# A change to a kernel

A Trainium2 kernel in raw Bass. Each change is traced through the code before it is run; then its result is given, and at the end why.

## The inputs

From the reference program:

~~~python
D_MODEL = 1024
BATCH = 1
SEQ = 256
DEPTH = 1
CHUNK = 64
Q_BLOCK = 128
SB_HEADS = 8
SB_HEAD_DIM = D_MODEL // SB_HEADS
SB_WIDTH = SB_HEADS * SB_HEAD_DIM
RET_HEADS = 4
RET_KEY_DIM = D_MODEL // RET_HEADS
RET_VAL_DIM = D_MODEL // RET_HEADS
RET_QK_WIDTH = RET_HEADS * RET_KEY_DIM
RET_WIDTH = RET_HEADS * RET_VAL_DIM
ROPE_BASE = 10000.0
EPS = 1e-6
SPLIT_SIZES = (SB_WIDTH, SB_WIDTH, SB_WIDTH, SB_WIDTH,
               RET_QK_WIDTH, RET_QK_WIDTH, RET_WIDTH, RET_WIDTH,
               D_MODEL, D_MODEL)
IN_COLS = sum(SPLIT_SIZES)
SPLIT_POINTS = tuple(int(v) for v in np.cumsum(SPLIT_SIZES)[:-1])
MLA_HEADS = 8
QK_NOPE = 64
QK_ROPE = 32
QK_HEAD = QK_NOPE + QK_ROPE
V_HEAD = 64
Q_LORA = 256
KV_LORA = 128
ROPE_THETA = 10000.0
RWKV_HEADS = 8
RWKV_HEAD = 64
RWKV_DIM = RWKV_HEADS * RWKV_HEAD
DECAY_LORA = 64
AAA_LORA = 64
GATE_LORA = 128
GN_EPS = 64e-5
PEER_HEADS = 8
N_KEYS = 128
N_EXPERTS = N_KEYS * N_KEYS
D_KEY = 256
HALF_KEY = D_KEY // 2
TOPK = 16
def setup_inputs(seed=0):
    out = dict(first_inputs(seed))
    for name, value in second_inputs(seed + 1).items():
        if name != "x":
            out[name + "_2"] = value
    return out
def setup_inputs(seed=0):
    import zlib
    import numpy as np
    out = dict(_drawn_inputs(seed))
    spreads = {}
    factors = {'b_merge': 8.0,
     'sb_q_gain': 8.0,
     'sb_k_gain': 8.0,
     'ret_out_gain': 3.529,
     'norm_mix_2': 5.083,
     'q_a_norm_2': 64.0,
     'w_uq_2': 17.644,
     'kv_a_norm_2': 64.0,
     'q_norm_2': 64.0,
     'k_norm_2': 64.0,
     'w_decay_up_2': 64.0,
     'w_aaa_up_2': 3.545,
     'aaa_base_2': 5.002,
     'k_k_2': 64.0,
     'k_a_2': 7.525,
     'r_k_2': 4.091,
     'ln_x_w_2': 64.0,
     'ln_x_b_2': 200.0,
     'norm_ffn_2': 39.168,
     'w_ukv_2': 5.022,
     'w_o_mla_2': 4.987,
     'decay_base_2': 8.0,
     'w_query_2': 8.0,
     'sub_keys1_2': 8.0,
     'sub_keys2_2': 8.0,
     'expert_down_2': 8.0,
     'expert_up_2': 8.0}
    for name, (base, spread) in spreads.items():
        noise = np.random.default_rng([zlib.crc32(name.encode()), seed]).standard_normal(out[name].shape)
        drawn = base * np.exp(spread * noise) if base else spread * noise
        out[name] = __import__('jax').numpy.asarray(drawn.astype(out[name].dtype))
    for name, factor in factors.items():
        out[name] = (out[name] * factor).astype(out[name].dtype)
    return out
~~~

## The kernel

This version passes the check below. Parts that the changes do not touch are left out, as marked.

~~~python
from contextlib import ExitStack
import numpy as np
import concourse.bass as bass
from concourse import mybir
from concourse.alu_op_type import AluOpType as ALU
F32 = mybir.dt.float32
I32 = mybir.dt.int32
U32 = mybir.dt.uint32
F32R = mybir.dt.float32r
ACT = mybir.ActivationFunctionType
AX = mybir.AxisListType.X
P = 128
S = 256
TT = S // P
D = 1024
KT = D // P
CW = 512
EPS = 1e-6
SB_H, SB_D = 8, 128
RET_H, RET_D, CHUNK = 4, 256, 64
MLA_H, NOPE, ROPE, VH, QH = 8, 64, 32, 64, 96
# ... lines 22 to 29 left out
Q_, K_, V_, G_, RQ, RK, RV, RG, M1, M2 = range(10)
# ... lines 31 to 71 left out
    at, where = 0, {}
# ... lines 73 to 78 left out
        self.used, self.at = [0] * 8, {}
    def use(self, key, b):
        assert key not in self.at, key
        self.at[key] = (b, self.used[b])
# ... lines 83 to 86 left out
        self.eng, self.sem, self.n = eng, sem, 0
    def settle(self, instruction):
        instruction.then_inc(self.sem, 1)
        self.n += 1
        self.eng.wait_ge(self.sem, self.n)
# ... lines 92 to 94 left out
def program(nc, ctx, I, out):
    pe, v, a, g, sp = nc.tensor, nc.vector, nc.scalar, nc.gpsimd, nc.sync
    def sem(name):
        return ctx.enter_context(nc.semaphore(name))
    psum = Banks()
    full = [sem(f"bank{b}_full") for b in range(8)]
    free = [sem(f"bank{b}_free") for b in range(8)]
    v_own, a_own, g_own = Own(v, sem("vector_own")), Own(a, sem("scalar_own")), Own(g, sem("pool_own"))
    tokens_in = [sem("tokens0_in"), sem("tokens1_in")]
    start_in, first_in, merge_in, mod_in = sem("start_in"), sem("first_in"), sem("merge_in"), sem("mod_in")
    second_in, third_in, peer_in = sem("second_in"), sem("third_in"), sem("peer_in")
    x_out, x_in, out_done = sem("x_out"), sem("x_in"), sem("out_done")
# ... lines 107 to 126 stand in the diff
    mod_out = [sem(f"mod_out{j}") for j in range(2)]
    sb_squared, sb_summed, sb_rooted, sb_gated = sem("sb_squared"), sem("sb_summed"), sem("sb_rooted"), sem("sb_gated")
# ... lines 129 to 156 left out
    cursor = [(nc.sbuf_base + 63) // 64 * 64]
    def carve(name, *shape, dt=F32):
        n = int(np.prod(shape)) * 4
        t = nc.alloc_sbuf_tensor_at(name, [P, *shape], dt, offset=cursor[0])
        cursor[0] += (n + 31) // 32 * 32
        assert cursor[0] <= nc.sbuf_usable_end, (name, cursor[0])
        return t.ap()
    bank = [ctx.enter_context(nc.psum_tensor(f"bank{b}", [P, CW], F32)).ap() for b in range(8)]
    def fill(key, b):
        b, n = psum.use(key, b)
        if n:
            pe.wait_ge(free[b], n)
        return bank[b]
    def filled(key):
        return full[psum.at[key][0]]
    def emptied(key):
        return free[psum.at[key][0]]
    def held(eng, key):
        b, n = psum.at[key]
        eng.wait_ge(full[b], n + 1)
        return bank[b]
    def clear(eng, key):
        b, n = psum.at[key]
        eng.wait_ge(free[b], n + 1)
    side_next, block_next = [0], [0]
# ... lines 182 to 184 left out
    ident = carve("ident", P)
    hT_at = cursor[0]
    hT = carve("hT", KT, S)
    hT_flat = hT.rearrange("p k n -> p (k n)")
    slot_at = cursor[0]
    slot = [carve(f"slot{j}", KT * CW) for j in range(2)]
    stat = carve("stat", 192)
# ... lines 192 to 198 stand in the diff
    zeros = carve("zeros", CW)
    persistent_top = cursor[0]
    def table(name):
        src, where = (I["first"], I["first_at"]) if name in I["first_at"] else (I["second"], I["second_at"])
        at, n = where[name]
        return src[:, at:at + n]
    w_in, w_in2, w_ada, mod_dram = I["w_in"][0], I["w_in_2"][0], I["w_ada_2"][0], I["mod_dram"]
# ... lines 206 to 216 left out
    def half_view(h):
        return slot[h // 2 % 2][:, h % 2 * (KT // 2) * CW:(h % 2 + 1) * (KT // 2) * CW].rearrange("p (k n) -> p k n", k=KT // 2)
# ... lines 219 to 231 left out
    P1 = carve("P1", TT, 10, D)
# ... lines 233 to 238 left out
    w_high_at = {h: h % 3 for h in range(40)}
    w_high_at.update({40 + n: (1, 2, 0, 3)[n % 4] for n in range(12)})
    w_low = []
# ... lines 242 to 255 stand in the diff
    ret_T = [carve(f"ret_T{j}", 2, 2, TT * P) for j in range(2)]
    ret_w = [carve(f"ret_w{j}", 3 * P) for j in range(2)]
    cursor[0] = work_top
# ... lines 259 to 265 stand in the diff
    cursor[0] = hT_at
    h_lo = carve("h_lo", KT, S)
# ... lines 268 to 273 left out
    cursor[0] = persistent_top
# ... lines 275 to 293 left out
    kpe = carve("kpe", TT, 1, ROPE)
    tmp = carve("tmp", TT, MLA_H * P)
# ... lines 296 to 307 stand in the diff
    Qv = Qm.rearrange("p t (h d) -> p t h d", h=MLA_H)
    KVv = KVm.rearrange("p t (h d) -> p t h d", h=MLA_H)
# ... lines 310 to 315 left out
    cursor[0] = block2_top
# ... lines 317 to 325 left out
    cursor[0] = mla_weights
    alpha, u0 = carve("alpha", TT, RD), carve("u0", TT, RD)
    cursor[0] = mu_at
# ... lines 329 to 337 left out
    cursor[0] = temps
    AT, BT, D1, D2, XI, YI, T1_ = (carve(n, TT, RH, RN) for n in ("AT", "BT", "D1", "D2", "XI", "YI", "T1_"))
    cursor[0] = temps
# ... lines 341 to 360 left out
    cursor[0] = slot_at + 4 * KT * CW
    up_low = [carve(f"up_low{j}", D) for j in range(4)]
    cursor[0] = hT_at
    hT_low = carve("hT_low", KT, S)
    cursor[0] = lasting_top
# ... lines 366 to 375 left out
    cursor[0] = gelu_at
    A_low = [carve(f"A_low{n}", S) for n in range(N_KEYS)]
    for j, at in enumerate((4 * 4 * D, 5 * 4 * D, 0, 4 * D)):
        cursor[0] = lasting_top + at
# ... lines 380 to 384 left out
    cursor[0] = gelu_at + 4 * KEPT * S
# ... lines 386 to 400 left out
    cursor[0] = gelu_at
# ... lines 402 to 417 left out
        block_next[0] = (b + 1) % 4
        sums = fill(key, b)[:, 0:w.shape[2]]
# ... lines 420 to 423 left out
    def pe_three(o, lhs, lhs_high, rhs, rhs_high, start, stop):
        pe.matmul(o, lhsT=lhs_high.bitcast(F32R), rhs=rhs_high.bitcast(F32R), start=start, stop=False,
                  skip_group_check=True)
        pe.matmul(o, lhsT=lhs_high.bitcast(F32R), rhs=rhs.bitcast(F32R), start=False, stop=False,
                  skip_group_check=True)
        return pe.matmul(o, lhsT=lhs.bitcast(F32R), rhs=rhs_high.bitcast(F32R), start=False, stop=stop,
                         skip_group_check=True)
# ... lines 431 to 444 stand in the diff
                             half == 0 and k == 0, half == 1 and k == KT // 2 - 1)
            if half:
                m.then_inc(filled(key), 1)
            elif t == 1:
                m.then_inc(half_done, 1)
    def pe_block(name, lhs, t, part=0, parts=1):
# ... lines 451 to 453 left out
        w = chunk_view(name)
# ... lines 455 to 466 stand in the diff
        for qk in range(2):
# ... lines 468 to 470 left out
    def pe_sb_score(i, j):
# ... lines 472 to 504 left out
    def pe_ret_weigh(i, j):
# ... lines 506 to 510 left out
        pe.matmul(o[:, RET_D:], lhsT=w[:, T1], rhs=x[1], start=False, stop=True).then_inc(filled(("reto", i, j)), 1)
    def pe_first_block():
        pe.wait_ge(start_in, 48)
        for t in range(TT):
            pe_features("h1", P1[:, :, Q_, :], 0, t)
# ... lines 516 to 522 stand in the diff
                    step(i, 0)
                    step(i, 1)
            for i in range(2):
                step = {2: pe_ret_turn, 3: pe_ret_score, 4: pe_ret_weigh}.get(x - RET[i])
                if step:
                    step(i, 0)
                    step(i, 1)
            if x == 39:
# ... lines 531 to 545 stand in the diff
                    clear(pe, ("oaT", 2 * t))
# ... lines 547 to 591 left out
    def pe_mla():
# ... lines 593 to 601 left out
        for t in range(TT):
# ... lines 603 to 609 stand in the diff
# ... lines 610 to 616 left out
        for i in range(2):
            for q, step in enumerate((None, pe_mla_turn, pe_mla_score, pe_mla_keys)):
# ... lines 619 to 624 stand in the diff
# ... lines 625 to 627 left out
    def pe_rwkv():
        for j, n in ((3, 256), (1, CW), (0, CW), (2, CW)):
            for t in range(TT):
                clear(pe, ("rw", j, 0, t))
                b = side(("shift", j, t))
                at = slice(MLA_IN + j * CW, MLA_IN + j * CW + n)
                m = pe.matmul(b[:, 0:n], lhsT=shift, rhs=P2[:, t, at], start=True, stop=(t == 0))
# ... lines 635 to 640 stand in the diff
            for w in range(2):
                pe.transpose(b[0:64, w * P:(w + 1) * P], x[:, 64 * w:64 * w + 64], ident)
            pe.transpose(b[:, 2 * P:3 * P], x[:, 2 * 64:], ident).then_inc(filled(("ldT", t)), 1)
# ... lines 644 to 896 left out
    def v_rstd(dst, sums, count):
        v.wait_ge(count[0], count[1])
        v_own.settle(v.reciprocal(dst, sums))
    def v_norm(tmp, base, t):
# ... lines 901 to 909 stand in the diff
                clear(v, key)
                v.tensor_tensor(to, to, over_tokens(bias, 4 * k, 4), ALU.add).then_inc(h_biased, 1)
# ... lines 912 to 943 stand in the diff
# ... lines 944 to 946 left out
            v_low(lo[at], b.rearrange("p (k n) -> p k n", k=4), hi[at]).then_inc(emptied((tag, k)), 1)
# ... lines 948 to 999 left out
    def v_project(c, t):
        if c < 16:
            v_take(("in", c, 0, t), P1c[:, t, c * CW:(c + 1) * CW])
# ... lines 1003 to 1009 stand in the diff
    def v_first_block():
        for k, x in enumerate((1.0, EPS, GN_EPS)):
            v.memset(col[:, k:k + 1], x).then_inc(constants_set, 1)
        v.memset(zeros, 0.0).then_inc(zeros_set, 1)
        for t in range(TT):
            v.wait_ge(tokens_in[t], 16)
# ... lines 1016 to 1029 stand in the diff
                    step(i, 0)
                    step(i, 1)
            for i in range(2):
# ... lines 1033 to 1037 left out
                step = {2: v_ret_turn, 3: v_ret_score}.get(q)
                if step:
                    step(i, 0)
                    step(i, 1)
# ... lines 1042 to 1055 stand in the diff
                v.wait_ge(ret_gated, 1)
# ... lines 1057 to 1063 left out
        at = slice(part * CW, (part + 1) * CW)
        key = name
# ... lines 1066 to 1079 left out
    def v_merge():
# ... lines 1081 to 1089 stand in the diff
        v.wait_ge(ret_squared, 1)
# ... lines 1091 to 1125 left out
        clear(v, ("out", 1, 0, 0))
# ... lines 1127 to 1138 stand in the diff
            v_rstd(r, r, (lat_rooted, j + 1))
# ... lines 1140 to 1195 left out
        for t, at in enumerate((slice(0, P), slice(P, 3 * P))):
# ... lines 1197 to 1208 left out
    def v_mla():
# ... lines 1210 to 1221 stand in the diff
        for half in range(2):
# ... lines 1223 to 1235 left out
        for dst, src, f, x, n, at in ((qh, Qv, 0, q_gain[:, 0:NOPE], NOPE, 0), (qh, Qv, 1, q_gain[:, NOPE:], ROPE, NOPE),
                                      (kh, KVv, 2, k_gain[:, 0:NOPE], NOPE, 0)):
# ... lines 1238 to 1248 left out
        v_take(("rw", 2, 0, 0), P2[:, 0, MLA_IN + 2 * CW:MLA_IN + 3 * CW])
# ... lines 1250 to 1260 stand in the diff
    def v_rwkv():
# ... lines 1262 to 1295 left out
        v.wait_ge(keys_decayed, 1)
# ... lines 1297 to 1302 stand in the diff
        for t in range(TT):
# ... lines 1304 to 1373 left out
    def v_mix():
# ... lines 1375 to 1391 left out
        for part in range(2):
# ... lines 1393 to 1398 stand in the diff
            v.tensor_tensor(aside2[:, 0, at], b, gt[:, at], ALU.mult).then_inc(emptied(("out2", c, 0, 0)), 1)
            clear(v, ("out2", c, 0, 0))
            v.tensor_tensor(X[:, 0, at], X[:, 0, at], aside2[:, 0, at], ALU.add).then_inc(x_half, 1)
        v_norm(peer_tmp, 4, 0)
# ... lines 1403 to 1416 stand in the diff
        v_high(hT_high, hT).then_inc(h_high_ready, 1)
# ... lines 1418 to 1432 left out
        sums = cand.rearrange("p o a b -> p o (a b)")
# ... lines 1434 to 1553 left out
    def a_load(dst, src, count):
        a.dma_start(dst, src, allow_slow_non_contiguous=True).then_inc(count, 16)
# ... lines 1556 to 1563 left out
    def a_root(dst, sums, n, eps_col, count):
        a.activation(dst, sums, ACT.Sqrt, bias=col[:, eps_col:eps_col + 1], scale=1.0 / n).then_inc(count, 1)
    def a_squares(tmp, base, t):
        a.activation(tmp[:, t, :], X[:, t, :], ACT.Square, accum_out=stat[:, t:t + 1]).then_inc(squared, 1)
        a.wait_ge(squared, base + t + 1)
# ... lines 1569 to 1578 stand in the diff
        for name, ap in (("cos", cos1), ("sin", sin1)):
# ... lines 1580 to 1587 left out
    def a_sb_squares():
# ... lines 1589 to 1591 left out
        for t in range(TT):
# ... lines 1593 to 1602 stand in the diff
            m = a.activation(sb_e[j], z[:, 0:3 * P], ACT.Abs)
# ... lines 1604 to 1607 left out
        for j in range(2):
            a.activation(sb_e[j], sb_e[j], ACT.Ln, bias=col[:, 0:1]).then_inc(sb_softplus, 1)
# ... lines 1610 to 1612 left out
    def a_ret_turn(i, j):
        b = held(a, ("retT", i, j, 1))
        a.copy(ret_T[j][:, 1, :, :], b.rearrange("p (h n) -> p h n", h=2)).then_inc(emptied(("retT", i, j, 1)), 1)
    def a_ret_weigh(i, j):
        o = held(a, ("reto", i, j))
        h = 2 * i + j
        a.copy(P1[:, :, RQ, h * RET_D:(h + 1) * RET_D], o.rearrange("p (t d) -> p t d", t=TT)
# ... lines 1620 to 1626 stand in the diff
    def a_turn_split(tag, hi):
        for k in range(4):
            b = held(a, (tag, k))
            at = (slice(None), slice(k % 2 * 4, k % 2 * 4 + 4), slice(k // 2 * P, (k // 2 + 1) * P))
            a.copy(hi[at].bitcast(F32R), b.rearrange("p (k n) -> p k n", k=4)).then_inc(turn_high, 1)
    def a_first_block():
        a.wait_ge(constants_set, 3)
        a.activation(cs[:, 0:1], col[:, 0:1], ACT.Sqrt)
# ... lines 1635 to 1650 stand in the diff
                a_take(("in", c, 0, 1), P1c[:, 1, c * CW:(c + 1) * CW])
            for i in range(4):
# ... lines 1653 to 1659 stand in the diff
                step = {2: a_ret_turn, 4: a_ret_weigh}.get(x - RET[i])
# ... lines 1661 to 1663 left out
            if x == 1:
# ... lines 1665 to 1673 stand in the diff
                        clear(a, ("in", c, 0, t))
                a.activation(P1[:, :, G_, :], P1[:, :, G_, :], ACT.Silu).then_inc(sb_gated, 1)
            if x == 33:
# ... lines 1677 to 1679 left out
                a.activation(P1[:, :, RG, :], P1[:, :, RG, :], ACT.Silu).then_inc(ret_gated, 1)
            if x == 28:
                a_merge_loads()
            if x == 36:
# ... lines 1684 to 1689 stand in the diff
        a_split(42)
        a_split(43)
        for t in range(TT):
            for c in range(16, 20):
                clear(a, ("in", c, 0, t))
            a.activation(P1[:, t, M1:M2 + 1, :], P1[:, t, M1:M2 + 1, :], ACT.Sigmoid).then_inc(merge_gated, 1)
# ... lines 1696 to 1717 left out
    def a_second_loads():
# ... lines 1719 to 1728 left out
        a_load(lora[0:64, 1, :], I["w_aaa_up_2"][0], second_in)
# ... lines 1730 to 1736 stand in the diff
        a_load(mu, I["mu_shift_2"][0].partition_broadcast(P), third_in)
# ... lines 1738 to 1752 left out
        for t, at in enumerate((slice(0, P), slice(P, 3 * P))):
# ... lines 1754 to 1829 left out
    def a_states():
# ... lines 1831 to 1838 left out
# ... lines 1839 to 1844 stand in the diff
        a_root(ys, ys, RN, 2, y_rooted)
# ... lines 1846 to 1924 left out
# ... lines 1925 to 1946 stand in the diff
        for j, n in ((3, 256), (1, CW), (0, CW), (2, CW)):
# ... lines 1948 to 1953 left out
            clear(g, ("upto", t))
# ... lines 1955 to 1960 stand in the diff
    def g_experts():
        g.wait_ge(zeroed, 16)
        for c in range(4):
            g.wait_ge(picks_ready, 3 * (c + 1))
            for h in range(PAIRS * c, PAIRS * (c + 1)):
                for t in range(TT):
# ... lines 1967 to 1969 left out
# ... lines 1970 to 1976 stand in the diff
        sp.dma_start(X[:, 0, :], I["x"][0, 0:P, :]).then_inc(tokens_in[0], 16)
        sp.dma_start(ident, table("ident")).then_inc(start_in, 16)
        sp.dma_start(X[:, 1, :], I["x"][0, P:, :]).then_inc(tokens_in[1], 16)
        sp.dma_start(gain1, I["norm_gain"][0].rearrange("(k p) -> p k", p=P),
# ... lines 1981 to 2019 stand in the diff
# ... lines 2020 to 2043 left out
    def s_experts():
# ... lines 2045 to 2052 left out
        for t in range(TT):
            sp.wait_ge(scattered[t][1], 16 * TOPK * PEER_H // 2)
# ... lines 2055 to 2058 left out
            s_up(p)
# ... lines 2060 to 2065 stand in the diff
                at = slice(half * CW, (half + 1) * CW)
                sp.wait_ge(scaled_ready, 2 * t + half + 1)
                sp.dma_start(out[0, t * P:(t + 1) * P, at], scaled[:, t, at]).then_inc(out_done, 16)
        sp.wait_ge(out_done, 16 * 4)
# ... lines 2070 to 2073 left out
def kernel(**inputs):
# ... lines 2075 to 2077 left out
    arrays, I = {}, {}
    def give(name, a):
        arrays[f"in_{name}_dram"] = a
        I[name] = nc.dram_tensor(f"in_{name}_dram", a.shape, mybir.dt.from_np(a.dtype), kind="ExternalInput").ap()
# ... lines 2082 to 2086 left out
    I["x_dram"] = nc.dram_tensor("x_dram", [S, D], F32, kind="Internal").ap()
    I["mod_dram"] = nc.dram_tensor("mod_dram", [1, 6 * D], F32, kind="Internal").ap()
# ... lines 2089 to 2091 left out
~~~

## The check

Each version is built for the chip and then run in the instruction-level simulator with its race detector on. The run must end, and the outputs must be finite and agree with the reference within bounds. A version can fail by a data race, a semaphore race, a deadlock, NaN or inf, wrong values, a read of memory that it has not written, or a refusal by the build. The simulator fills memory that was never written with NaN and refuses most reads of bytes that still belong to an earlier tile. The race detector takes semaphore waits and drains, with what follows from them, as order. Queue order serves between TensorE's matmuls and transposes, except in the row-tile case below; on another engine it does not order a compute instruction's write after an earlier compute instruction's read, whatever the distance. It also counts as data races, when nothing orders them, two engines on one PSUM bank and 32-partition quadrant, reads included; two matmuls from different row tiles of one tiling mode into one bank and quadrant; and two Pool instructions in which different Q7 cores both read or both write the same 16 partitions, the cores being counted from each operand's start partition. A wait on an engine's compute instruction covers its earlier compute instructions. Most reads of SBUF or PSUM bytes last written under another tensor's name are refused, padding included.

## Change 1, to the kernel above

~~~diff
--- before.py
+++ after.py
@@ -107,20 +107,20 @@
     chunk_in = [sem("slot0_in"), sem("slot1_in")]
     constants_set, silu_done = sem("constants_set"), sem("silu_done")
     squared, rooted, normed, h_biased = sem("squared"), sem("rooted"), sem("normed"), sem("h_biased")
-    AW = 256
-    SB, RET = [14 + 4 * i for i in range(4)], [30, 34]
-    ADA = (6, 18)
-    ada_at = {x: p for p, x in enumerate((1, 3, 5, 7, 11, 13))}
-    rows = [(5, 1, 0), (6, 0, 0), (8, 1, 1), (9, 0, 1), (12, 1, 2), (15, 1, 3), (16, 0, 2), (19, 1, 4), (21, 1, 5), (24, 1, 6),
-            (28, 1, 7), (30, 1, 8)]
-    row_at = {x: (n, who, m) for n, (x, who, m) in enumerate(rows)}
-    row_of = {(who, m): n for n, (x, who, m) in enumerate(rows)}
-    ada_load = {int((10.2 * (p - 1) + 8) / 6.7 + 3.99): p for p in range(2, ADA[1])}
-    ada_b_load = {rows[n - 2][0] + 6: n for n in range(2, len(rows))}
-    assert len(ada_load) == ADA[1] - 2 and len(ada_b_load) == len(rows) - 2
+    SB, RET = [12 + 5 * i for i in range(4)], [32, 35]
+    ada_at = {x: p for p, x in enumerate((1, 3, 5, 7, 11, 13, 14, 16, 18, 19, 21, 24, 26, 28, 29, 31))}
+    EARLY, PIECES = len(ada_at), 24
+    ada_x = list(ada_at)
+    row_at = {ada_x[2 * r + 1] + 1: r for r in range(EARLY // 2)}
+    row_x = list(row_at)
+    late_row = {(0, 0): 8, (0, 3): 9, (1, 1): 10}
+    mod_at = [g * D + h * CW for g in (0, 1, 3, 4, 2, 5) for h in range(2)]
+    ada_load = {ada_x[p] + 5: p + 2 for p in range(EARLY - 2)}
+    ada_b_load = {row_x[r] + 6: r + 2 for r in range(EARLY // 2 - 2)}
     SPLIT = 26
-    ada_in = [[sem(f"ada{who}{j}_in") for j in range(2)] for who in ("v", "g")]
-    ada_b_in, ada_summed = [sem(f"ada_b{j}_in") for j in range(2)], [sem("ada_summed_v"), sem("ada_summed_g")]
+    ada_in, ada_late_in = [sem(f"ada{j}_in") for j in range(2)], sem("ada_late_in")
+    ada_b_in, late_b_in, ada_summed = [sem(f"ada_b{j}_in") for j in range(2)], sem("late_b_in"), sem("ada_summed")
+    late_out, gt_in = sem("late_out"), sem("gt_in")
     half_in, half_done = [sem(f"half{j}_in") for j in range(4)], sem("half_done")
     w_high, w_low_made = sem("w_high"), sem("w_low_made")
     h_rounded, h_split, turn_high = sem("h_rounded"), sem("h_split"), sem("turn_high")
@@ -192,7 +192,7 @@
     col = carve("col", 3)
     cT, cs = carve("cT", KT), carve("cs", KT)
     gain1 = carve("gain1", KT)
-    modT = carve("modT", 8, KT)
+    modT = carve("modT", 6, KT)
     lasting_top = cursor[0]
     X = carve("X", TT, D)
     gt = carve("gt", D)
@@ -242,14 +242,14 @@
     h_hi = carve("h_hi", KT, S)
     w_hi = [carve(f"w_hi{j}", KT // 2, CW) for j in range(3)]
     work_top = cursor[0]
-    ada_w = [[P1[:, j, at:at + 2, :].rearrange("p g d -> p (g d)").rearrange("p (k n) -> p k n", k=KT) for j in range(2)]
-             for at in (RQ, M1)]
+    ada_w = [P1[:, j, M1:M2 + 1, :].rearrange("p g d -> p (g d)").rearrange("p (k n) -> p k n", n=CW) for j in range(2)]
+    ada_acc = [gt[:, j * CW:(j + 1) * CW] for j in range(2)]
+    h_raw = [P1[:, t, K_, :].rearrange("p (k n) -> p k n", k=KT) for t in range(TT)]
     sb_n = [carve(f"sb_n{j}", TT, 2, P) for j in range(2)]
     sb_T = [carve(f"sb_T{j}", 2, TT * P) for j in range(2)]
     sb_e = [carve(f"sb_e{j}", 3 * P) for j in range(2)]
     sb_p = [carve(f"sb_p{j}", 3 * P) for j in range(2)]
     sb_w = [carve(f"sb_w{j}", 3 * P) for j in range(2)]
-    ada_acc = [[carve(f"ada_acc{j}", 2 * AW) for j in range(2)], [gt[:, j * 2 * AW:(j + 1) * 2 * AW] for j in range(2)]]
     cursor[0] = work_top
     ret_t = [carve(f"ret_t{j}", TT, 2, P) for j in range(2)]
     ret_n = [carve(f"ret_n{j}", TT, 2, 2, P) for j in range(2)]
@@ -259,7 +259,7 @@
     oa_hi, oa_lo = carve("oa_hi", KT, S), carve("oa_lo", KT, S)
     w_hi.append(carve("w_hi3", KT // 2, CW))
     mod_rows = carve("mod_rows", P)
-    ada_b = [carve(f"ada_b{j}", 2 * AW) for j in range(2)]
+    ada_b = [carve(f"ada_b{j}", CW) for j in range(2)]
     for j in range(4):
         cursor[0] = slot_at + j * KT // 2 * CW * 4
         w_low.append(carve(f"w_low{j}", KT // 2, CW))
@@ -296,12 +296,15 @@
     Qm, KVm = carve("Qm", TT, MLA_H * QH), carve("KVm", TT, MLA_H * P)
     qh, kh = carve("qh", TT, MLA_H, QH), carve("kh", TT, MLA_H, QH)
     cs2 = carve("cs2", 4, TT * ROPE // 2)
-    ropet = [carve(f"ropet{j}", TT, MLA_H, ROPE // 2) for j in range(2)]
-    rope_c = carve("rope_c", TT, MLA_H, ROPE // 2)
     mla_i = [carve(f"mla_i{j}", TT, 2, QH) for j in range(4)]
     mla_T = [carve(f"mla_T{j}", 4, P) for j in range(4)]
     mla_s = [carve(f"mla_s{j}", 3 * P) for j in range(4)]
+    mla_w_at = cursor[0]
     mla_w = [carve(f"mla_w{j}", 3 * P) for j in range(4)]
+    ada_late, late_b = carve("ada_late", KT // 2, CW), ada_b[1]
+    cursor[0] = mla_w_at
+    ropet = [carve(f"ropet{j}", TT, MLA_H, ROPE // 2) for j in range(2)]
+    rope_c = carve("rope_c", TT, MLA_H, ROPE // 2)
     om = tmp[:, :, 0:MLA_H * VH]
     omT = hT_flat[:, 0:4 * S].rearrange("p (k n) -> p k n", k=4)
     st4 = stat[:, 112:144].rearrange("p (j n) -> p j n", j=4)
@@ -431,14 +434,14 @@
     def pe_halves(name, hi, lo, t, halves):
         i = chunk_at[name]
         key = (*name, 0, t)
-        if halves[0] == 0:
+        if key not in psum.at:
             b = block_next[0]
             block_next[0] = (b + 1) % 4
             fill(key, b)
         sums = bank[psum.at[key][0]]
         for half in halves:
             h = 2 * i + half
-            pe.wait_ge(w_low_made, h + 1)
+            pe.wait_ge(w_low_made, h)
             for k in range(KT // 2):
                 at = (slice(None), half * KT // 2 + k, slice(t * P, (t + 1) * P))
                 m = pe_three(sums, lo[at], hi[at], w_low[h % 4][:, k, :], w_hi[w_high_at[h]][:, k, :],
@@ -455,12 +458,26 @@
         n = w.shape[2] // parts
         pe_sums((*name, part, t), lhs, w[:, :, part * n:(part + 1) * n], t)
         chunk_end[name] = (*name, part, t)
-    def pe_ada_row(x):
-        if x in row_at:
-            n, who, m = row_at[x]
-            row = fill(("ada", n), 4 + n % 2)[0:1, :]
-            pe.wait_ge(ada_summed[who], 2 * m + 2)
-            pe.matmul(row, lhsT=col[:, 0:1], rhs=ada_acc[who][m % 2], start=True, stop=True).then_inc(filled(("ada", n)), 1)
+    def pe_first_half():
+        pe.wait_ge(half_in[0], 16)
+        for t in range(TT):
+            b = block_next[0]
+            block_next[0] = (b + 1) % 4
+            sums = fill(("in", 0, 0, t), b)
+            for k in (0, 1):
+                clear(pe, ("h1", t, k))
+            for k in range(KT // 2):
+                m = pe.matmul(sums, lhsT=h_raw[t][:, k, :], rhs=half_view(0)[:, k, :], start=(k == 0), stop=False,
+                              skip_group_check=True)
+        m.then_inc(half_done, 1)
+    def pe_ada_row(r, b):
+        row = fill(("ada", r), b)[0:1, :]
+        pe.wait_ge(ada_summed, 2 * r + 2)
+        pe.matmul(row, lhsT=col[:, 0:1], rhs=ada_acc[r % 2], start=True, stop=True).then_inc(filled(("ada", r)), 1)
+    def pe_late_row(r):
+        b = block_next[0]
+        block_next[0] = (b + 1) % 4
+        pe_ada_row(r, b)
     def pe_sb_turn(i, j):
         b = fill(("sbT", i, j), 4 + j)
         pe.wait_ge(sb_normed, 2 * i + j + 1)
@@ -516,7 +533,7 @@
         pe.wait_ge(constants_set, 3)
         for x in range(40):
             for i in range(4):
-                step = {1: pe_sb_turn, 2: pe_sb_score, 4: pe_sb_keep, 5: pe_sb_weigh}.get(x - SB[i])
+                step = {1: pe_sb_turn, 2: pe_sb_score, 5: pe_sb_keep, 6: pe_sb_weigh}.get(x - SB[i])
                 if step == pe_sb_turn and i == 0:
                     pe.wait_ge(first_in, 16 * 9)
                 if step:
@@ -531,15 +548,19 @@
                 for j in range(2):
                     clear(pe, ("sbo", 3, j))
                 pe_turn("oaT", tiles_of(P1[:, :, G_, :]))
-            if x < 2:
-                pe.wait_ge(h_split, 2 * x + 2)
-            for t in range(TT):
-                pe_halves(("in", x // 2), h_hi, h_lo, t, (x % 2,))
-            pe_ada_row(x)
+            if x == 0:
+                pe_first_half()
+            else:
+                for t in range(TT):
+                    if x == 1:
+                        pe.wait_ge(h_split, 2 * t + 2)
+                    pe_halves(("in", x // 2), h_hi, h_lo, t, (x % 2,))
+            if x in row_at:
+                pe_ada_row(row_at[x], 4 + row_at[x] % 2)
     def pe_merge():
         b = side(("modT",))
-        pe.wait_ge(mod_in, 48)
-        pe.transpose(b[:, 0:64], mod_rows[0:64, :], ident[0:64, 0:64]).then_inc(filled(("modT",)), 1)
+        pe.wait_ge(mod_in, 64)
+        pe.transpose(b[:, 0:48], mod_rows[0:48, :], ident[0:48, 0:48]).then_inc(filled(("modT",)), 1)
         for c in range(2):
             for t in range(TT):
                 if c == 0:
@@ -603,7 +624,7 @@
             pe_block(("rw", 1), hT, t)
         for k in range(2):
             clear(pe, ("latT", k))
-        pe.wait_ge(second_in, 16 * 25)
+        pe.wait_ge(second_in, 16 * 24)
         n = MLA_H * QH // 2
         for half in range(2):
             for t in range(TT):
@@ -619,6 +640,8 @@
                 if step:
                     for j in range(4):
                         step(i, j)
+                if (i, q) in late_row:
+                    pe_late_row(late_row[i, q])
                 pe_block(("gate", 2 * i + q // 2), hT, q % 2)
             for j in range(4):
                 pe_mla_weigh(i, j)
@@ -635,6 +658,7 @@
                 if t == 1:
                     m = pe.matmul(b[:, 0:n], lhsT=carry, rhs=P2[:, 0, at], start=False, stop=True)
                 m.then_inc(filled(("shift", j, t)), 1)
+        pe_late_row(11)
         pe.wait_ge(lora_in, 1)
         for t in range(TT):
             b, x = side(("ldT", t)), RW[:, t, 3 * RD:]
@@ -901,9 +925,11 @@
         r = stat[:, 2 + t:3 + t]
         v_rstd(r, r, (rooted, base + t + 1))
         v.tensor_scalar(tmp[:, t, :], X[:, t, :], r, None, ALU.mult).then_inc(normed, 1)
-    def v_features(tag, gain, bias, t):
+    def v_features(tag, gain, bias, t, raw=None):
         for k in range(2):
             key, to = (tag, t, k), hT[:, 4 * k:4 * k + 4, t * P:(t + 1) * P]
+            if raw is not None:
+                to = raw[:, 4 * k:4 * k + 4, :]
             b = held(v, key).rearrange("p (k n) -> p k n", k=4)
             v.tensor_tensor(to, b, over_tokens(gain, 4 * k, 4), ALU.mult).then_inc(emptied(key), 1)
             if bias is not None:
@@ -912,32 +938,43 @@
     def v_take(key, dst):
         b = held(v, key)
         v.tensor_copy(dst, b[:, 0:dst.shape[1]]).then_inc(emptied(key), 1)
-    def v_ada_sum(x):
-        if x in ada_at:
-            p = ada_at[x]
-            m = p // 2
-            acc, w = ada_acc[0][m % 2][:, p % 2 * AW:(p % 2 + 1) * AW], ada_w[0][p % 2]
-            v.wait_ge(ada_in[0][p % 2], 16 * (m + 1))
-            if m > 1:
-                held(v, ("ada", row_of[0, m - 2]))
-            v_own.settle(v.tensor_scalar(acc, w[:, 0, :], cs[:, 0:1], None, ALU.mult))
-            for k in range(1, KT):
-                i = v.scalar_tensor_tensor(acc, w[:, k, :], cs[:, k:k + 1], acc, ALU.mult, ALU.add)
-                if k < KT - 1:
-                    v_own.settle(i)
-            i.then_inc(ada_summed[0], 1)
-    def v_ada_row(x):
-        if x in row_at:
-            n, who, m = row_at[x]
-            b = held(v, ("ada", n))
-            v.wait_ge(ada_b_in[n % 2], 16 * (n // 2 + 1))
-            v.tensor_tensor(ada_b[n % 2][0:1, :], b[0:1, :], ada_b[n % 2][0:1, :], ALU.add).then_inc(emptied(("ada", n)), 1)
+    def v_ada_sum(p):
+        r = p // 2
+        if p < EARLY:
+            w = ada_w[p % 2]
+            v.wait_ge(ada_in[p % 2], 16 * (r + 1))
+        else:
+            w = ada_late
+            v.wait_ge(ada_late_in, 16 * (p - EARLY + 1))
+        acc = ada_acc[r % 2]
+        if p % 2:
+            v.wait_ge(ada_summed, p)
+        elif r > 1:
+            held(v, ("ada", r - 2))
+        for k in range(KT // 2):
+            c = cs[:, KT // 2 * (p % 2) + k:KT // 2 * (p % 2) + k + 1]
+            if p % 2 == 0 and k == 0:
+                m = v.tensor_scalar(acc, w[:, k, :], c, None, ALU.mult)
+            else:
+                m = v.scalar_tensor_tensor(acc, w[:, k, :], c, acc, ALU.mult, ALU.add)
+            if k < KT // 2 - 1:
+                v_own.settle(m)
+        m.then_inc(ada_summed, 1)
+    def v_ada_row(r):
+        b = held(v, ("ada", r))
+        if r < EARLY // 2:
+            to = ada_b[r % 2]
+            v.wait_ge(ada_b_in[r % 2], 16 * (r // 2 + 1))
+        else:
+            to = late_b
+            v.wait_ge(late_b_in, 16 * (r - EARLY // 2 + 1))
+        v.tensor_tensor(to[0:1, :], b[0:1, :], to[0:1, :], ALU.add).then_inc(emptied(("ada", r)), 1)
     def v_high(dst, src):
         return v.tensor_copy(dst.bitcast(F32R), src)
     def v_low(dst, src, high):
         return v.tensor_tensor(dst.bitcast(F32R), src, high, ALU.subtract)
     def v_split(h):
-        v.wait_ge(w_high, h + 1)
+        v.wait_ge(w_high, h)
         v_low(w_low[h % 4], half_view(h), w_hi[w_high_at[h]]).then_inc(w_low_made, 1)
     def v_turn_split(tag, hi, lo, n, banks=range(4)):
         for k in banks:
@@ -1003,7 +1040,6 @@
         else:
             if c == 16 and t == 0:
                 v.wait_ge(merge_in, 32)
-                v.wait_ge(ada_summed[1], ADA[1])
             b = held(v, ("in", c, 0, t))
             m = v.tensor_tensor(P1c[:, t, c * CW:(c + 1) * CW], b, bmerge[:, (c - 16) // 2, c % 2 * CW:(c % 2 + 1) * CW], ALU.add)
             m.then_inc(emptied(("in", c, 0, t)), 1)
@@ -1016,14 +1052,19 @@
             v_norm(P1[:, :, Q_, :], 0, t)
         v.wait_ge(start_in, 48)
         for t in range(TT):
-            v_features("h1", gain1, None, t)
-        v_split(0)
+            v_features("h1", gain1, None, t, h_raw[t])
+        for t in range(TT):
+            for k in range(2):
+                v.wait_ge(h_rounded, 2 * t + k + 1)
+                at = (slice(None), slice(4 * k, 4 * k + 4), slice(t * P, (t + 1) * P))
+                v_low(h_lo[at], h_raw[t][:, 4 * k:4 * k + 4, :], h_hi[at]).then_inc(h_split, 1)
         v_split(1)
         for x in range(40):
-            v_ada_row(x - 1)
+            if x - 1 in row_at:
+                v_ada_row(row_at[x - 1])
             for i in range(4):
                 q = x - SB[i]
-                step = {0: v_sb_norm, 1: v_sb_turn, 3: v_sb_score, 4: v_sb_keep, 5: v_sb_weigh}.get(q)
+                step = {0: v_sb_norm, 1: v_sb_turn, 3: v_sb_score, 5: v_sb_keep, 6: v_sb_weigh}.get(q)
                 if step == v_sb_weigh and i == 0:
                     v.wait_ge(sb_gated, 1)
                 if step:
@@ -1042,14 +1083,15 @@
             v_split(x + 2)
             if x == 0:
                 v.wait_ge(silu_done, 1)
-            v_ada_sum(x)
+            if x in ada_at:
+                v_ada_sum(ada_at[x])
             if x % 2 == 0 and x:
                 c = x // 2 - 1
                 for t in range(TT if c > 15 else 1):
                     v_project(c, t)
             if x in (9, 10):
                 v_sb_sums(x - 9)
-            if x == 13:
+            if x == 11:
                 v_sb_roots()
             if x == 37:
                 v.wait_ge(merge_in, 32)
@@ -1081,9 +1123,9 @@
         v_split(42)
         v_split(43)
         b = held(v, ("modT",))
-        v.tensor_copy(modT.rearrange("p a k -> p (a k)"), b[:, 0:64]).then_inc(emptied(("modT",)), 1)
+        v.tensor_copy(modT.rearrange("p a k -> p (a k)"), b[:, 0:48]).then_inc(emptied(("modT",)), 1)
         clear(v, ("modT",))
-        for k, x in ((1, 6), (4, 7)):
+        for k, x in ((1, 4), (3, 5)):
             m = v.scalar_tensor_tensor(modT[:, x, :], modT[:, k, :], 1.0, modT[:, x, :], ALU.add, ALU.mult)
         m.then_inc(mod_ready, 1)
         v.wait_ge(mod_ready, 1)
@@ -1127,12 +1169,12 @@
         v_norm(P2[:, :, 0:D], 2, 0)
         clear(v, ("out", 0, 0, 1))
         v.tensor_tensor(X[:, 1, 0:CW], X[:, 1, 0:CW], aside1[:, 1, 0:CW], ALU.add).then_inc(x_added, 1)
-        v_features("h2", modT[:, 6, :], modT[:, 0, :], 0)
+        v_features("h2", modT[:, 4, :], modT[:, 0, :], 0)
         clear(v, ("out", 1, 0, 1))
         v.tensor_tensor(X[:, 1, CW:], X[:, 1, CW:], aside1[:, 1, CW:], ALU.add).then_inc(x_added, 1)
         v.wait_ge(x_added, 2)
     def v_lat():
-        v.wait_ge(second_in, 16 * 25)
+        v.wait_ge(second_in, 16 * 24)
         clear(v, ("mla", 0, 1))
         for j, n in enumerate((Q_LORA, KV_LORA, ROPE)):
             r = stat[:, 48 + 2 * j:50 + 2 * j]
@@ -1210,12 +1252,14 @@
         v_norm(P2[:, :, 0:D], 2, 1)
         clear(v, ("h2", 0, 1))
         v_take(("mla", 0, 0), P2[:, 0, 0:MLA_IN])
-        v_features("h2", modT[:, 6, :], modT[:, 0, :], 1)
+        v_features("h2", modT[:, 4, :], modT[:, 0, :], 1)
         v_lat()
         v_angles()
         v_take(("rw", 0, 0, 0), P2[:, 0, MLA_IN:MLA_IN + CW])
+        v_ada_sum(16)
         v_turn("latT", by_tile(latT, 3), 2, 3)
         v_take(("rw", 1, 0, 0), P2[:, 0, MLA_IN + CW:MLA_IN + 2 * CW])
+        v_ada_sum(17)
         n = MLA_H * QH // 2
         for half in range(2):
             v_take(("uq", half, 0), Qm[:, 0, half * n:(half + 1) * n])
@@ -1250,11 +1294,19 @@
         v_take(("rw", 3, 0, 0), P2[:, 0, MLA_IN + 3 * CW:MLA_IN + 3 * CW + 256])
         for i in range(2):
             for q, step in enumerate((v_mla_stage, v_mla_turn, v_mla_score, v_mla_keys)):
+                if q == 2:
+                    v_ada_sum(19 + 3 * i)
                 for j in range(4):
                     step(i, j)
+                if q == 0:
+                    v_ada_row(8 + 2 * i)
+                    v_ada_sum(18 + 3 * i)
                 if q % 2 == 0:
                     c = 2 * i + q // 2
                     v_take(("gate", c, 0, 0), P2[:, 0, GATES + c * CW:GATES + (c + 1) * CW])
+            if i == 0:
+                v_ada_row(9)
+            v_ada_sum(20 + 3 * i)
             for j in range(4):
                 v_mla_weigh(i, j)
         v_turn("omT", by_tile(omT, 4), 2)
@@ -1297,6 +1349,7 @@
         v.tensor_tensor(beta, beta, a_, ALU.mult).then_inc(chains_ready, 1)
         for tag, dst in (("alphaT", arT[:, :, 0, :]), ("rhoT", arT[:, :, 1, :]), ("kappaT", kappaT), ("betaT", betaT)):
             v_turn(tag, by_tile(dst, 4), 2)
+        v_ada_row(11)
         v.wait_ge(bonus_raw, 1)
         v.tensor_reduce(bonus_h, by_head(y), AX, ALU.add).then_inc(bonus_ready, 1)
         clear(v, ("betaT", 1))
@@ -1393,6 +1446,7 @@
             for t in range(TT):
                 v_gated(("o_rwkv", part, t), part, t, lambda t, at: gate2(1, t, at), aside2, merged2, aside2, None)
         v_turn("m2T", by_tile(hT, KT), 4)
+        v.wait_ge(gt_in, 16)
         for c in range(2):
             at = slice(c * CW, (c + 1) * CW)
             b = held(v, ("out2", c, 0, 0))
@@ -1403,14 +1457,14 @@
         for c in range(2):
             at = slice(c * CW, (c + 1) * CW)
             if c:
-                v_features("h3", modT[:, 7, :], modT[:, 3, :], 0)
+                v_features("h3", modT[:, 5, :], modT[:, 2, :], 0)
             clear(v, ("out2", c, 0, 1))
             v_own.settle(v.tensor_tensor(aside2[:, 1, at], aside2[:, 1, at], gt[:, at], ALU.mult))
             v.tensor_tensor(X[:, 1, at], X[:, 1, at], aside2[:, 1, at], ALU.add).then_inc(x_added, 1)
         v.wait_ge(x_added, 4)
     def v_query():
         v_norm(peer_tmp, 4, 1)
-        v_features("h3", modT[:, 7, :], modT[:, 3, :], 1)
+        v_features("h3", modT[:, 5, :], modT[:, 2, :], 1)
         b = held(v, ("keysT",))
         v.tensor_copy(keysT, b[:, 0:2 * P].rearrange("p (k n) -> p k n", k=2)).then_inc(emptied(("keysT",)), 1)
         v.wait_ge(h_biased, 8)
@@ -1569,10 +1623,9 @@
         a_root(stat[:, 2 + t:3 + t], stat[:, t:t + 1], D, 1, rooted)
     def a_ada_store(x):
         if x in row_at:
-            n, who, m = row_at[x]
-            at = 2 * AW * (3 * who + m)
-            clear(a, ("ada", n))
-            a.dma_start(mod_dram[:, at:at + 2 * AW], ada_b[n % 2][0:1, :]).then_inc(mod_out[n % 2], 16)
+            r = row_at[x]
+            clear(a, ("ada", r))
+            a.dma_start(mod_dram[:, mod_at[r]:mod_at[r] + CW], ada_b[r % 2][0:1, :]).then_inc(mod_out[r % 2], 16)
     def a_first_loads():
         for name, ap in (("negtri", negtri), ("negones", negones), ("lt", lt), ("ltbias", ltbias)):
             a_load(ap, table(name), first_in)
@@ -1593,10 +1646,11 @@
             a.activation(sb_sq[:, t], P1[:, t, Q_:K_ + 1, :], ACT.Square).then_inc(sb_squared, 1)
     def a_mod_loads():
         for j in range(2):
-            a.wait_ge(mod_out[j], 16 * len(rows) // 2)
-        a_load(mod_rows[0:48, :], mod_dram.rearrange("a (r p) -> (a r) p", p=P), mod_in)
-        a_load(mod_rows[48:56, :], I["norm_mix_2"][0].rearrange("(r p) -> r p", p=P), mod_in)
-        a_load(mod_rows[56:64, :], I["norm_ffn_2"][0].rearrange("(r p) -> r p", p=P), mod_in)
+            a.wait_ge(mod_out[j], 16 * EARLY // 4)
+        for n, (at, g) in enumerate(((0, 0), (16, 3))):
+            a_load(mod_rows[at:at + 16, :], mod_dram[0, g * D:(g + 2) * D].rearrange("(r p) -> r p", p=P), mod_in)
+        a_load(mod_rows[32:40, :], I["norm_mix_2"][0].rearrange("(r p) -> r p", p=P), mod_in)
+        a_load(mod_rows[40:48, :], I["norm_ffn_2"][0].rearrange("(r p) -> r p", p=P), mod_in)
     def a_sb_score(i):
         for j in range(2):
             z = held(a, ("sbz", i, j))
@@ -1620,7 +1674,7 @@
                ).then_inc(emptied(("reto", i, j)), 1)
     def a_split(h):
         a.wait_ge(half_in[h % 4], 16 * (h // 4 + 1))
-        used = [g for g in range(h) if w_high_at[g] == w_high_at[h]]
+        used = [g for g in range(1, h) if w_high_at[g] == w_high_at[h]]
         if used:
             half_used(a, used[-1])
         a.copy(w_hi[w_high_at[h]].bitcast(F32R), half_view(h)).then_inc(w_high, 1)
@@ -1635,16 +1689,18 @@
         for t in range(TT):
             a.wait_ge(tokens_in[t], 16)
             a_squares(P1[:, :, Q_, :], 0, t)
-        a_split(0)
         for t in range(TT):
             for k in range(2):
                 clear(a, ("h1", t, k))
                 at = (slice(None), slice(4 * k, 4 * k + 4), slice(t * P, (t + 1) * P))
-                a.copy(h_hi[at].bitcast(F32R), hT[at]).then_inc(h_rounded, 1)
+                a.copy(h_hi[at].bitcast(F32R), h_raw[t][:, 4 * k:4 * k + 4, :]).then_inc(h_rounded, 1)
         a_split(1)
         a.wait_ge(start_in, 48)
         a.activation(cs, cT, ACT.Silu).then_inc(silu_done, 1)
         for x in range(40):
+            if x == 11:
+                a.wait_ge(sb_summed, 1)
+                a_root(stat[:, 0:32], stat[:, 0:32], SB_D, 1, sb_rooted)
             a_split(x + 2)
             if x % 2 == 0 and 0 < x <= 32:
                 c = x // 2 - 1
@@ -1653,7 +1709,7 @@
                 q = x - SB[i]
                 if q == 2:
                     a_sb_score(i)
-                if q == 4:
+                if q == 5:
                     a_sb_keep(i, 0)
                     a_sb_keep(i, 1)
             for i in range(2):
@@ -1665,9 +1721,6 @@
                 a_first_loads()
             if x == 8:
                 a_sb_squares()
-            if x == 11:
-                a.wait_ge(sb_summed, 1)
-                a_root(stat[:, 0:32], stat[:, 0:32], SB_D, 1, sb_rooted)
             if x == 17:
                 for c in range(4, 8):
                     for t in range(TT):
@@ -1684,6 +1737,8 @@
                 a_mod_loads()
             if x == 39:
                 a_turn_split("oaT", oa_hi)
+                for j in range(2):
+                    clear(a, ("reto", 1, j))
                 a.activation(ret_sq, ret_o, ACT.Square).then_inc(ret_squared, 1)
             a_ada_store(x - 2)
     def a_merge():
@@ -1730,7 +1785,6 @@
         a_load(w_gate, I["w_gate_up_2"][0], second_in)
         a_load(lora[64:65, 0, :], I["decay_base_2"], second_in)
         a_load(lora[64:65, 1, :], I["aaa_base_2"], second_in)
-        a_load(gt, mod_dram[0, 2 * D:3 * D].partition_broadcast(P), second_in)
         for name in ("k_k_2", "k_a_2", "ln_x_w_2", "ln_x_b_2"):
             a_load(vec[name], I[name][0].partition_broadcast(P), third_in)
         a_load(vec["r_k_2"], I["r_k_2"][0].rearrange("h d -> (h d)").partition_broadcast(P), third_in)
@@ -1839,6 +1893,8 @@
         for t in range(TT):
             a_take(("yd", t), y[:, t, :])
     def a_mix():
+        a.wait_ge(late_out, 16 * 4)
+        a_load(gt, mod_dram[0, 2 * D:3 * D].partition_broadcast(P), gt_in)
         a.wait_ge(y_centred, 1)
         a.activation(ysq, y, ACT.Square).then_inc(y_squared, 1)
         a.wait_ge(y_summed, 1)
@@ -1925,22 +1981,31 @@
     a_mix()
     a_query()
     a_experts()
-    def g_first_block():
-        for n, (t, k) in enumerate(((0, 0), (1, 0), (0, 1), (1, 1))):
-            at = (slice(None), slice(4 * k, 4 * k + 4), slice(t * P, (t + 1) * P))
-            g.wait_ge(h_rounded, 2 * t + k + 1)
-            g.tensor_tensor(h_lo[at].bitcast(F32R), hT[at], h_hi[at], ALU.subtract).then_inc(h_split, 1)
-        g.wait_ge(silu_done, 1)
-        for p in range(ADA[1]):
-            m = p // 2
-            acc, w = ada_acc[1][m % 2][:, p % 2 * AW:(p % 2 + 1) * AW], ada_w[1][p % 2]
-            g.wait_ge(ada_in[1][p % 2], 16 * (m + 1))
-            g_own.settle(g.tensor_tensor(w, w, cs.unsqueeze(2).broadcast_to([P, KT, AW]), ALU.mult))
-            for k in (4, 2):
-                g_own.settle(g.tensor_tensor(w[:, 0:k, :], w[:, 0:k, :], w[:, k:2 * k, :], ALU.add))
-            if m > 1:
-                held(g, ("ada", row_of[1, m - 2]))
-            g.tensor_tensor(acc, w[:, 0, :], w[:, 1, :], ALU.add).then_inc(ada_summed[1], 1)
+    def g_late_piece(p):
+        r, k = p // 2, p % 2 * D // 2
+        if p > EARLY:
+            g.wait_ge(ada_summed, p)
+        g.dma_start(ada_late, w_ada[k:k + D // 2, mod_at[r]:mod_at[r] + CW].rearrange("(k p) n -> p k n", p=P)
+                    ).then_inc(ada_late_in, 16)
+    def g_late_bias(r):
+        if r > EARLY // 2:
+            g.wait_ge(late_out, 16 * (r - EARLY // 2))
+        g.dma_start(late_b[0:1, :], I["b_ada_2"][:, mod_at[r]:mod_at[r] + CW]).then_inc(late_b_in, 16)
+    def g_late_store(r):
+        clear(g, ("ada", r))
+        g.dma_start(mod_dram[:, mod_at[r]:mod_at[r] + CW], late_b[0:1, :]).then_inc(late_out, 16)
+    def g_late():
+        held(g, ("out", 1, 0, 1))
+        for j in range(2):
+            g.wait_ge(mod_out[j], 16 * EARLY // 4)
+        g_late_bias(8)
+        g_late_piece(16)
+        for r in range(8, 12):
+            g_late_piece(2 * r + 1)
+            if r < 11:
+                g_late_piece(2 * r + 2)
+                g_late_store(r)
+                g_late_bias(r + 1)
     def g_rwkv():
         g.wait_ge(x_added, 2)
         g.wait_ge(third_in, 16 * 6)
@@ -1955,6 +2020,7 @@
         g.tensor_tensor(kappa, kx, beta, ALU.mult).then_inc(keys_decayed, 1)
         g_own.settle(g.tensor_tensor(y, r_, kx, ALU.mult))
         g.tensor_tensor(y, y, both(vec["r_k_2"]), ALU.mult).then_inc(bonus_raw, 1)
+        g_late_store(11)
         g.wait_ge(y_centred, 1)
         g.wait_ge(bonus_ready, 1)
         g.tensor_tensor(by_head(v_), by_head(v_), each(bonus_h), ALU.mult).then_inc(bonus_v, 1)
@@ -1970,7 +2036,7 @@
                     for k in range(TOPK):
                         g.indirect_dma_start(C_dram, bass.IndirectOffsetOnAxis(ap=places[:, x, k:k + 1], axis=0),
                                              gates[:, x, k:k + 1], None, compute_op=ALU.add).then_inc(scattered[t][h % 2], 16)
-    g_first_block()
+    g_late()
     g_rwkv()
     g_experts()
     def s_start():
@@ -1981,39 +2047,30 @@
                      allow_slow_non_contiguous=True).then_inc(start_in, 16)
         sp.dma_start(cT, I["c_2"][0].rearrange("(k p) -> p k", p=P),
                      allow_slow_non_contiguous=True).then_inc(start_in, 16)
-    def s_ada(who, p):
-        at = AW * (ADA[0] * who + p)
+    def s_ada(p):
+        r, k = p // 2, p % 2 * D // 2
         if p > 1:
-            sp.wait_ge(ada_summed[who], p - 1)
-        sp.dma_start(ada_w[who][p % 2], w_ada[:, at:at + AW].rearrange("(k p) n -> p k n", p=P)).then_inc(ada_in[who][p % 2], 16)
-    def s_ada_b(n):
-        x, who, m = rows[n]
-        at = 2 * AW * (3 * who + m)
-        if n > 1:
-            sp.wait_ge(mod_out[n % 2], 16 * (n // 2))
-        sp.dma_start(ada_b[n % 2][0:1, :], I["b_ada_2"][:, at:at + 2 * AW]).then_inc(ada_b_in[n % 2], 16)
+            sp.wait_ge(ada_summed, p - 1)
+        sp.dma_start(ada_w[p % 2], w_ada[k:k + D // 2, mod_at[r]:mod_at[r] + CW].rearrange("(k p) n -> p k n", p=P)
+                     ).then_inc(ada_in[p % 2], 16)
+    def s_ada_b(r):
+        if r > 1:
+            sp.wait_ge(mod_out[r % 2], 16 * (r // 2))
+        sp.dma_start(ada_b[r % 2][0:1, :], I["b_ada_2"][:, mod_at[r]:mod_at[r] + CW]).then_inc(ada_b_in[r % 2], 16)
     def s_halves():
         for h in range(2 * SPLIT):
-            if h in ada_load:
-                s_ada(1, ada_load[h])
-            if h - 4 in ada_at and ada_at[h - 4] + 2 < ADA[0]:
-                s_ada(0, ada_at[h - 4] + 2)
-            if h in ada_b_load:
-                s_ada_b(ada_b_load[h])
             if h > 3:
                 half_used(sp, h - 4)
             name, w, c0, n = chunks[h // 2]
             rows = slice(h % 2 * D // 2, (h % 2 + 1) * D // 2)
             sp.dma_start(half_view(h), w[rows, c0:c0 + n].rearrange("(k p) n -> p k n", p=P)).then_inc(half_in[h % 4], 16)
-            if h == 1:
-                s_ada(1, 0)
-            if h == 2:
-                s_ada(0, 0)
-                s_ada(1, 1)
-            if h == 3:
-                s_ada(0, 1)
-                s_ada_b(0)
-                s_ada_b(1)
+            if h in (2, 3):
+                s_ada(h - 2)
+                s_ada_b(h - 2)
+            if h in ada_load:
+                s_ada(ada_load[h])
+            if h in ada_b_load:
+                s_ada_b(ada_b_load[h])
     def s_chunks():
         for i, (name, w, c0, n) in enumerate(chunks):
             if i < SPLIT:
@@ -2060,6 +2117,7 @@
         sp.wait_ge(x_out, 16)
         sp.wait_ge(tile_done, N_KEYS // 2)
         sp.dma_start(X_back, I["x_dram"].rearrange("(t p) d -> p t d", p=P)).then_inc(x_in, 16)
+        sp.wait_ge(late_out, 16 * 4)
         sp.dma_start(gt_back, mod_dram[0, 5 * D:6 * D].partition_broadcast(P)).then_inc(x_in, 16)
         for t in range(TT):
             for half in range(2):
~~~

### Trace

1. Hunks in order.
 - Semaphores and schedule: SB, RET, `ada_at` (16 early pieces), `late_row`, `mod_at`; `ada_summed` becomes one semaphore.
 - `modT` shrinks to 6 rows. `ada_w` lies in P1 M1/M2, `ada_acc` in `gt`, `h_raw` in P1 K_. `ropet` is laid over `mla_w`, and `ada_late` and `late_b` are added.
 - PE: raw first half, `w_low_made` offset, `pe_ada_row`, `pe_late_row`.
 - Vector: `v_features` raw output, `v_ada_sum(p)`, `v_ada_row(r)`, split offsets, late calls in `v_mla` and `v_rwkv`.
 - Scalar: stores, mod loads, `a_split`, `gt` load moved into `a_mix`.
 - Pool: first block removed, `g_late` added.
 - SP: one piece stream, plus a `late_out` wait before `gt_back`.

2. First half. `pe_first_half` waits `half_in[0]` for 16 and clears `("h1", t, k)`, so `h_raw` and the weights have landed. Does the second half still find its bank? `if key not in psum.at` skips the fill at x=1 because the key exists. The first matmul has `start=(k == 0)`, and `pe_three` at half 1 has start False, so the group accumulates. `half_done` becomes 1, which is what half 0 gave before.

3. Split counts. `a_split(1)` makes `w_high` 1, and `v_split(1)` waits 1 and makes `w_low_made` 1. PE at h=1 waits 1. At h=20 both counts are 20 after the twentieth split, and at h=51 they are 51. For `w_hi[0]`, h=3 has no earlier user because half 0 is never split, and `range(1, h)` matches that. The counts agree.

4. `h_raw` reuse. Can `v_take` at x=6 overwrite P1 K_ while it is still read? Vector reads it in `v_low`, which increments `h_split`. PE waits `h_split` for 2 and 4 at x=1 before it fills the chunk that Vector later holds. Scalar's copy is covered by Vector's wait on `h_rounded`, and PE's own reads precede the bank's increment. The chain orders all of them. `h_lo` shares hT's address, but every h1 read now names `h_lo`, `h_hi` or `h_raw`.

5. Early pieces. `ada_x` is 1, 3, 5, 7, 11, 13, 14, 16, 18, 19, 21, 24, 26, 28, 29, 31. Piece 2 is loaded at h=6 after `ada_summed` 1; piece 9 at h=21 after 8; piece 15 at h=33 after 14. Could the load come too late for Vector? The tightest gap is piece 9, needed at Vector x=19. SP's h=21 needs half 17 used, and Vector has already supplied split 21 by then. It cannot block. The last read of `ada_w` gives `ada_summed` 16, PE waits 16 at x=32 for row 7, and chunk 16 fills at x=33, so the M1 write at x=34 is ordered.

6. Early rows. PE rows fall at x = 4, 8, 14, 17, 20, 25, 29, 32. Row r waits `2 * r + 2`: row 0 waits 2 (pieces 0 and 1, by x=3) and row 7 waits 16 (x=31). Vector takes each one iteration later and Scalar stores it two later. `mod_out[j]` ends at 64, and `16 * EARLY // 4` is 64. Each piece is 4 × 512 and fits the 2048-element view; `cs` indices 0–3 and 4–7 match row offsets 0 and 512.

7. Modulation rows. Groups 0, 1 go to rows 0–15, groups 3, 4 to 16–31, and the gains to 32–47. `mod_in` is 4 × 16 = 64. The pairs (1,4) and (3,5) and the uses `modT[:, 2, :]`, `modT[:, 5, :]` agree with that layout.

8. SB and RET shifts. RET[0]=32 coincides with keep of SB[3]=27, as 30 did with 26 before, so the overlay of `ret_t` on `sb_n` keeps its relative order. With RET[1]=35, `v_ret_score(0)` at x=35 precedes rotate 1 in the loop over i, and its bank is filled after the turn's transposes. Bank choices of those helpers are in lines left out.

9. Late pieces, Pool side. `g_late` issues bias 8 and piece 16, then for r=8: piece 17 (waits 17), piece 18 (waits 18), store 8, bias 9. For r=9: pieces 19, 20, store 9, bias 10. For r=10: piece 21 waits `ada_summed` 21, piece 22 waits 22. `ada_late` is single-buffered and each wait matches the previous sum. Other occupants of `ada_late` and `late_b` between blocks are in lines left out.

10. Late pieces, Vector against PE, by hand.
 - Vector sums 16 and 17 before the loop, so `ada_summed` is 18.
 - i=0, q=0: `v_ada_row(8)`. PE's `late_row` (0,0) waits `2*8+2` = 18, which is met. Then sum 18 gives 19.
 - i=0, q=2: `v_ada_sum(19)` gives 20. PE row 9 at (0,3) waits 20, which is met. `v_ada_row(9)` passes, and `v_ada_sum(20)` gives 21.
 - i=1, q=0: `v_ada_row(8 + 2 * i)` is row 10, and `v_ada_sum(18 + 3 * i)`, piece 21, comes after it.

11. Can row 10 be filled at that point? PE traces it at `(1, 1): 10` through `pe.wait_ge(ada_summed, 2 * r + 2)`, which is 22. The count is 21: pieces 0 to 20, one increment each. The twenty-second comes only from Vector's `v_ada_sum(21)`, queued behind `held(v, ("ada", 10))`. Could that hold pass on an older fill? It waits `full[b]` for n+1 with this key's own n, so it needs exactly this matmul. No other engine increments `ada_summed`. The Trainium skill's PSUM page calls the ScalarE, VectorE and GpSimdE queues strict FIFO, so the later sum cannot overtake. PE waits on Vector and Vector on PE.

12. Remaining places. Moving `gt`'s load behind `late_out` 64 orders it after PE read `ada_acc`, and Vector waits `gt_in` 16. `second_in` falls by the one removed load, 25 to 24. Both would close, but the run does not reach the final late store.

13. Weighing. The cycle at row 10 holds on every schedule: Vector needs matmul row 10, and that matmul needs piece 21, which Vector sums afterwards. Overlay questions around `ada_late`, `late_b` and the unseen carves are only possible faults. The forecast is that the run halts in the MLA part of the second block.

Verdict before the run: it deadlocks (chance of passing: 3 in 100).

### Result

The version deadlocked.

~~~text
DeadlockException: Deadlock detected!
simulate(): machine quiescent with 52 timeline(s) still parked — deadlock:
  core 0 I-11485: parked on SemWait { wait: SyncWait { sync_type: semaphore, id: 101, ant_name: Some("bank1_full"), wait_mode: sem_ge_imm, wait_value: Some(20), wait_reg: None }, receive_overhead_ns: 11 }
  core 0 I-14705: parked on SemWait { wait: SyncWait { sync_type: semaphore, id: 102, ant_name: Some("bank2_full"), wait_mode: sem_ge_imm, wait_value: Some(20), wait_reg: None }, receive_overhead_ns: 8 }
  core 0 I-16575: parked on SemWait { wait: SyncWait { sync_type: semaphore, id: 145, ant_name: Some("ada_summed"), wait_mode: sem_ge_imm, wait_value: Some(22), wait_reg: None }, receive_overhead_ns: 8 }
  core 0 I-17569: parked on SemWait { wait: SyncWait { sync_type: semaphore, id: 102, ant_name: Some("bank2_full"), wait_mode: sem_ge_imm, wait_value: Some(20), wait_reg: None }, receive_overhead_ns: 0 }
[cut]
~~~

## Trying a fix

Step 11 found this fault: the park on `ada_summed` at 22 is row 10's matmul. `v_ada_row(8 + 2 * i)` precedes the sum at i=1. The repair must place `v_ada_sum(21)` first; reading at q=1 also matches `late_row`'s (1, 1). Rows 8, 9 and 11 have their sums beforehand.

~~~diff
--- before.py
+++ after.py
@@ -1300,6 +1300,9 @@
                     step(i, j)
                 if q == 0:
-                    v_ada_row(8 + 2 * i)
+                    if i == 0:
+                        v_ada_row(8)
                     v_ada_sum(18 + 3 * i)
+                if (i, q) == (1, 1):
+                    v_ada_row(10)
                 if q % 2 == 0:
                     c = 2 * i + q // 2
~~~

Vector now brings `ada_summed` to 22 before it holds row 10, after its own turn steps. Piece 21 follows store 9, already enabled by row 9; piece 22 precedes store 10 on Pool, and piece 23 follows it, so sums 22 and 23 stay reachable. Counts and memory are unchanged. The remaining risk is a fault the deadlock hid: the bank of row 11, or an overlay of `ada_late` or `late_b` in lines left out. Chance of passing: 73 in 100.

The patched version passed the check.

The run confirms that the deadlock is gone and that nothing it hid fails this check; the patched version was not run on a chip. The patch cures the order. Row 10's read, and so its store, comes one `q` later, and nothing of the change is lost. "is row 10's matmul" goes too far: Pool's `g_late_piece(22)` also waits for 22. Summing before the row at `q == 0` is another candidate, resting on left-out turn lines.

## Why change 1 failed

The rule is that an engine executes its stream in order, so every increment that an awaited matmul needs must stand ahead of the hold on that matmul, unless another engine supplies it. It comes from the code's counts and the semaphore waits.

Before the change, Vector's own sums stood at x = 1, 3, 5, 7, 11 and 13, each pair ahead of the row that PE multiplied at x = 6, 9 and 16 and that Vector read one iteration later; Pool summed the others.

A chip would hang too, since these are ordinary semaphore waits (not run).

The trace in hindsight. The forecast was right, for the real cause, and step 11 decided it.

Step 5 is imprecise in "The tightest gap is piece 9": that load is at h=21 for x=19, a gap of 2, which is the largest, but pieces 6, 7, 10, 14 and 15 share it (piece 15 is loaded at h=33 for x=31). The conclusion is unharmed.

Steps 8 and 9 left bank choices and the occupants of `ada_late` and `late_b` to left-out lines. The patched version keeps those lines, so under this check they raise no fault. The trace named no second certain fault.

To carry over. When producer sums and consumer rows are interleaved by hand on one in-order engine, tabulate the semaphore count at each hold and check that every increment the awaited matmul needs from that engine stands earlier in its stream. Do this for each loop trip: i = 0 closed here and i = 1 did not.
